# A change to a kernel

A Trainium2 kernel in raw Bass. Each change is traced through the code before it is run; then its result is given, and at the end why.

## The inputs

From the reference program:

~~~python
D_MODEL = 1024
BATCH = 1
SEQ = 512
DEPTH = 2
DEC_BATCH = 8
DEC_SEQ = 4
PAST_LEN = 1024
PAGE_SIZE = 128
HEAD_DIM = 64
N_HEADS_A = 8
N_KV_A = 2
KV_REP = N_HEADS_A // N_KV_A
WINDOW = 128
ROT_DIM = HEAD_DIM // 4
ROPE_THETA = 500000.0
ATTN_SCALE = HEAD_DIM ** -0.5
NEG_INF = -1e30
N_HEADS_B = 4
DK_B = 128
DV_B = 128
HGRN_CHUNK = 64
N_B_LAYERS = (DEPTH + 1) // 2
CONV_W = 31
N_KEYS = 128
N_EXPERTS = N_KEYS * N_KEYS
PEER_HEADS = 8
PEER_TOPK = 16
PEER_DKH = 128
PEER_BLOCK = 256
NORM_EPS = 1e-6
QA = N_HEADS_A * HEAD_DIM
KVA = N_KV_A * HEAD_DIM
QB = N_HEADS_B * DK_B
VB = N_HEADS_B * DV_B
IN0_SPLITS = (QA, QA + KVA, QA + 2 * KVA, QA + 2 * KVA + QB, QA + 2 * KVA + 2 * QB, QA + 2 * KVA + 2 * QB + VB)
IN0_WIDTH = QA + 2 * KVA + 2 * QB + 2 * VB
MIX0_WIDTH = QA + VB
kernel_name = 'hybrid_swa_hgrn2_conformer_peer_step'
_drawn_inputs = setup_inputs
def setup_inputs(seed: int = 0) -> dict:
    key = jax.random.key(seed)
    ks = jax.random.split(key, 26)
    f32 = jnp.float32
    nrm = lambda k, shape, scale: jax.random.normal(k, shape, f32) * scale
    return {
        'x_prompt': nrm(ks[0], (BATCH, SEQ, D_MODEL), 1.0),
        'x_sample': nrm(ks[1], (DEC_BATCH, DEC_SEQ, D_MODEL), 1.0),
        'cache_swa_k': nrm(ks[2], (DEC_BATCH, WINDOW, N_KV_A, HEAD_DIM), 1.0),
        'cache_swa_v': nrm(ks[3], (DEC_BATCH, WINDOW, N_KV_A, HEAD_DIM), 1.0),
        'state_hgrn': nrm(ks[4], (DEC_BATCH, N_HEADS_B, DK_B, DV_B), 0.5),
        'state_conv': nrm(ks[5], (DEC_BATCH, CONV_W - 1, D_MODEL), 0.5),
        'norm_mix_g': 1.0 + nrm(ks[6], (DEPTH, D_MODEL), 0.05),
        'norm_ffn_g': 1.0 + nrm(ks[7], (DEPTH, D_MODEL), 0.05),
        'w_in0': nrm(ks[8], (D_MODEL, IN0_WIDTH), D_MODEL ** -0.5),
        'attn_q_norm_g': 1.0 + nrm(ks[9], (HEAD_DIM,), 0.05),
        'attn_k_norm_g': 1.0 + nrm(ks[10], (HEAD_DIM,), 0.05),
        'attn_sinks': nrm(ks[11], (N_HEADS_A,), 0.5),
        'hgrn_lb': nrm(ks[12], (N_B_LAYERS + 1, QB), 0.5),
        'hgrn_o_norm_g': 1.0 + nrm(ks[13], (DV_B,), 0.05),
        'w_out0': nrm(ks[14], (MIX0_WIDTH, D_MODEL), MIX0_WIDTH ** -0.5),
        'conv_w_pw1': nrm(ks[15], (D_MODEL, 2 * D_MODEL), D_MODEL ** -0.5),
        'conv_b_pw1': nrm(ks[16], (2 * D_MODEL,), 0.02),
        'conv_w_dw': nrm(ks[17], (CONV_W, D_MODEL), CONV_W ** -0.5),
        'conv_b_dw': nrm(ks[18], (D_MODEL,), 0.02),
        'conv_ln_g': 1.0 + nrm(ks[19], (D_MODEL,), 0.05),
        'conv_ln_b': nrm(ks[20], (D_MODEL,), 0.02),
        'conv_w_pw2': nrm(ks[21], (D_MODEL, D_MODEL), D_MODEL ** -0.5),
        'peer_w_q': nrm(ks[22], (DEPTH, D_MODEL, PEER_HEADS * 2 * PEER_DKH), D_MODEL ** -0.5),
        'peer_keys': nrm(ks[23], (DEPTH, PEER_HEADS, 2, N_KEYS, PEER_DKH), PEER_DKH ** -0.5),
        'peer_u': nrm(ks[24], (DEPTH, N_EXPERTS, D_MODEL), D_MODEL ** -0.5),
        'peer_v': nrm(ks[25], (DEPTH, N_EXPERTS, D_MODEL), PEER_HEADS ** -0.5),
    }
def setup_inputs(seed=0):
    import zlib
    import numpy as np
    out = dict(_drawn_inputs(seed))
    spreads = {}
    factors = {'attn_sinks': 4.58, 'conv_b_pw1': 2.703, 'conv_ln_b': 3.026}
    for name, (base, spread) in spreads.items():
        noise = np.random.default_rng([zlib.crc32(name.encode()), seed]).standard_normal(out[name].shape)
        drawn = base * np.exp(spread * noise) if base else spread * noise
        out[name] = __import__('jax').numpy.asarray(drawn.astype(out[name].dtype))
    for name, factor in factors.items():
        out[name] = (out[name] * factor).astype(out[name].dtype)
    return out
~~~

## The kernel

This version passes the check below. Parts that the changes do not touch are left out, as marked.

~~~python
from contextlib import ExitStack
import concourse.bass as bass
from concourse import mybir
F32 = mybir.dt.float32
F32R = mybir.dt.float32r
U32 = mybir.dt.uint32
ALU = mybir.AluOpType
ACT = mybir.ActivationFunctionType
X = mybir.AxisListType.X
P = 128
D = 1024
KC = D // P
NP, NS, SB, ST = 512, 32, 8, 4
NT = NP + NS
# ... lines 15 to 142 left out
MC = {"blk": (0, 128), "rot": (128, 128), "band": (256, 256), "band0": (512, 256), "dec": (768, 132),
# ... lines 144 to 146 left out
def build(nc, xT, stream, utab, vtab, params, consts, mconsts, reset, keysT, kcacheT, vcache, kvcache_n, state_h, convT,
          yT, kwin_p, vwin_p, hs_p, cb_p, kwin_s, vwin_s, hs_s, cb_s):
    ctx = ExitStack()
    with ctx:
        def sb(name, shape, dt=F32, where=ctx):
            return where.enter_context(nc.sbuf_tensor(name, shape, dt))
        def sem(name):
            return ctx.enter_context(nc.semaphore(name))
# ... lines 155 to 194 left out
        with ExitStack() as z:
            gates = sb("gates", [P, 16, NT], F32, z)
            hf_mix = gates[:, 0:8, :]
            zq = sb("zq", [P, 5, NT], F32, z)
            krp = sb("krp", [P, P + NT], F32, z)
            krz = sb("krz", [P, 2, P + NT], F32, z)
# ... lines 201 to 221 left out
        sm = [scr1[:, 512 * i:512 * i + 512].rearrange("p (g k) -> p g k", g=2) for i in range(2)]
        pT = [scr1[:, 1024 + 512 * i:1536 + 512 * i].rearrange("p (a q) -> p a q", a=4) for i in range(2)]
        Sb = [scr1[:, o:o + 512].rearrange("p (h v) -> p h v", h=4) for o in (0, 1536)]
        krz1 = krz[:, :, :].rearrange("p g n -> p (g n)")
        Ssm = [a[:, o:o + 512].rearrange("p (h v) -> p h v", h=4)
               for a, o in ((scr1, 512), (scr1, 1024), (krz1, 0), (krz1, 512))]
        Snew = [state2[:, 0, :].rearrange("p (h v) -> p h v", h=4), state2[:, 1, :].rearrange("p (h v) -> p h v", h=4),
                vT[:, 0:512].rearrange("p (h v) -> p h v", h=4), krp[:, 0:512].rearrange("p (h v) -> p h v", h=4)]
# ... lines 230 to 294 left out
        PA, PB = psum[0:2], psum[2:4]
# ... lines 296 to 330 left out
        s_ev = sem("projection_evacuated")
# ... lines 332 to 335 left out
        V = nc.vector
        A = nc.scalar
        T = nc.tensor
# ... lines 339 to 346 left out
            def step(self, ins):
                self.done(ins)
                self.sync()
# ... lines 350 to 402 left out
                    for h in range(ND // 64):
                        if i == TILES_BEFORE[8 * h + 7] - 1:
                            write_gates(l, h)
            for t in range(T_EXP[0]):
                load(t)
            experts(0)
            for t in range(T_PW1, T_EXP[1]):
                load(t)
            experts(1)
        s_qsum = sem("qk_sum_done")
        s_qroot = sem("qk_root_ready")
        s_qn = sem("qk_normed")
        s_qrot = sem("qk_rotated")
        s_qr = sem("qk_roped")
        s_vt = sem("v_transposed")
        s_vev = sem("v_tokens_ready")
        s_pad = sem("pads_zeroed")
        s_s = sem("scores_done")
        s_sm = sem("masked_scores_ready")
        s_nm = sem("neg_max_ready")
        s_pe = sem("exps_ready")
        s_p = sem("probs_ready")
        s_t = sem("probs_transposed")
        s_pt = sem("probs_T_ready")
        s_o = sem("attn_done")
        s_oe = sem("attn_evacuated")
        s_dq = sem("decode_q_ready")
        s_dv = sem("decode_v_ready")
        s_dvt = sem("decode_v_transposed")
        s_ds = sem("decode_scores_done")
        s_dnm = sem("decode_neg_max_ready")
        s_de = sem("decode_exps_ready")
        s_dp = sem("decode_probs_ready")
        s_dt = sem("decode_probs_transposed")
        s_dpt = sem("decode_probs_T_ready")
        s_do = sem("decode_attn_done")
        s_dend = sem("decode_attn_stored")
        s_h = sem("hgrn_operands_ready")
        s_hd = sem("hgrn_dve_stage")
        s_lbx = sem("lower_bound_shifted")
        s_lb = sem("lower_bound_exps_ready")
        s_ha = sem("hgrn_act_stage")
        s_tr = sem("tile_k_v_transposed")
        s_vtile = sem("tile_v_ready")
        s_km = sem("chunk_k_ready")
        s_at = sem("tile_scores_done")
        s_am = sem("tile_scores_masked")
        s_oc = sem("chunk_out_done")
        s_oce = sem("tile_out_evacuated")
        s_kv = sem("chunk_kv_done")
        s_S = sem("state_updated")
        s_sl = [sem(f"sample_state_loaded{i}") for i in range(4)]
        s_so = [sem(f"sample_state_stored{i}") for i in range(4)]
        s_hsp = sem("prompt_state_stored")
        s_hsq = sem("head_squares_ready")
        s_hs = sem("head_sum_done")
        s_hr = sem("head_root_ready")
        s_mixf = sem("mixer_out_ready")
        s_sc = sem("key_scores_done")
        s_scf = sem("key_scores_read")
        s_gx = sem("gate_shifted")
        s_ge = sem("gate_exp_ready")
        s_sel = sem("selection_ready")
        s_selT = sem("selection_transposed")
        s_slT = sem("selection_T_ready")
        s_oh = sem("dve_onehots_ready")
        s_oha = sem("act_onehots_ready")
        s_ht = sem("lone_tokens_transposed")
        s_hx = sem("lone_tokens_ready")
        s_gi = sem("row_numbers_ready")
        s_row = [sem(f"row{i}_loaded") for i in range(ROW_SLOTS)]
        s_rd = sem("row_consumed")
        s_ag = sem("lone_gelu_ready")
        s_wv = sem("lone_weights_ready")
# ... lines 477 to 494 left out
        def wait_x(eng, n, k):
            if n == 1:
                eng.wait_ge(s_res, k + 1)
            elif n == 2:
# ... lines 499 to 509 left out
        def _(pe):
# ... lines 511 to 526 left out
                        pe.wait_ge(s_hl, 8 * H_EVENT[event] + k + 1)
                    for i, (w, h) in enumerate(((ring_hi, hh), (ring_hi, hl), (ring_lo, hh))):
                        for a in range(2):
                            m = T.matmul(PA[t % 2][:, a, 0:HALF], w[:, ring_slot(t), k * P:(k + 1) * P],
                                         h[:, k, a * HALF:(a + 1) * HALF],
                                         start=(k == 0 and i == 0), stop=(k == KC - 1 and i == 2))
                m.then_inc(s_used, 1)
            def qk_sum(j):
                pe.wait_ge(s_ev, j + 1)
                if j >= 1:
                    pe.wait_ge(s_qroot, j)
                for a in range(2):
                    m = T.matmul(PB[0][:, a, 0:HALF], mcc("blk"), sqz[j % 2][:, a * HALF:(a + 1) * HALF],
                                 start=True, stop=True)
                m.then_inc(s_qsum, 1)
            def qk_rot(j):
                pe.wait_ge(s_qn, j + 1)
                if j >= 1:
                    pe.wait_ge(s_qr, j)
                for a in range(2):
                    m = T.matmul(PB[1][:, a, 0:HALF], mcc("rot"), zq[:, j, a * HALF:(a + 1) * HALF],
                                 start=True, stop=True)
                m.then_inc(s_qrot, 1)
            def kv_tokens():
                pe.wait_ge(s_qr, 5)
                pe.wait_ge(s_ev, 6)
                for b in range(NBLK):
                    T.transpose(PB[0][:, 0, b * P:(b + 1) * P], vT[:, b * P:(b + 1) * P], ident)
                T.transpose(PB[0][:, 1, 0:P], krp[:, NP:NP + P], ident)
                T.transpose(PB[0][0:NS, 1, P:2 * P], krp[:, P + NP:P + NT], ident)
                T.transpose(PB[0][0:NS, 1, 2 * P:3 * P], vT[:, NP:NT], ident).then_inc(s_vt, 1)
            def scores(u):
                blk, j = divmod(u, 4)
                if u >= 2:
                    pe.wait_ge(s_sm, u - 1)
                else:
                    pe.wait_ge(s_vev, 2)
                    pe.wait_ge(s_pad, 4)
                for g in range(2):
                    m = T.matmul(PB[0][:, u % 2, g * 256:(g + 1) * 256], zq[:, j, blk * P:(blk + 1) * P],
                                 krz[:, g, blk * P:blk * P + 256], start=True, stop=True)
                m.then_inc(s_s, 1)
            def p_transpose(u):
                pe.wait_ge(s_p, u + 1)
                if u >= 1:
                    pe.wait_ge(s_pt, u)
                for g in range(2):
                    for b in range(2):
                        m = T.transpose(PB[1][:, 0, (2 * g + b) * P:(2 * g + b + 1) * P],
                                        sm[u % 2][:, g, b * P:(b + 1) * P], ident)
                m.then_inc(s_t, 1)
            def pv(u):
                blk, j = divmod(u, 4)
                pe.wait_ge(s_pt, u + 1)
                if u >= 1:
                    pe.wait_ge(s_oe, u)
                for g in range(2):
                    for b in range(2):
                        m = T.matmul(PB[1][64 * g:64 * g + 64, 1, 0:P],
                                     vtok[:, blk + b, 64 * g:64 * g + 64], pT[u % 2][:, 2 * g + b, :],
                                     start=(b == 0), stop=(b == 1))
                m.then_inc(s_o, 1)
            def decode_scores():
                pe.wait_ge(s_dq, 1)
                pe.wait_ge(s_oe, 16)
                for b in range(SB):
                    m = T.transpose(PB[1][0:ST, b // 4, (b % 4) * P:(b % 4 + 1) * P],
                                    vT[:, NP + ST * b:NP + ST * b + ST], ident)
                m.then_inc(s_dvt, 1)
                for b in range(SB):
                    m = T.matmul(PB[0][32 * (b % 4):32 * (b % 4) + 32, b // 4, 0:WIN + ST],
                                 qbd[:, b, :, :, :].rearrange("p g r t -> p (g r t)"), kcat[:, b, :],
                                 start=True, stop=True)
                m.then_inc(s_ds, 1)
            def decode_transpose():
                pe.wait_ge(s_dv, 1)
                pe.wait_ge(s_dp, 1)
                for c in range(2):
# ... lines 605 to 608 left out
            def decode_values():
                pe.wait_ge(s_dpt, 1)
                for b in range(SB):
                    q = slice(32 * (b % 4), 32 * (b % 4) + 32)
# ... lines 613 to 617 left out
            def tile_scores(b):
# ... lines 619 to 624 left out
                for h in range(4):
                    m = T.transpose(PA[b % 2][0:R, 1, h * P:(h + 1) * P], gates[:, 12 + h, off:off + R], ident)
# ... lines 627 to 652 left out
            def chunk_out(s):
# ... lines 654 to 661 left out
                for h in range(4):
                    c = h * P + off - tb * P
                    m = T.matmul(PB[0][:, tb % 2, c:c + C], st[:, h, :], gates[:, 4 + h, off:off + C],
# ... lines 665 to 674 left out
            def retrieval(l):
                pe.wait_ge(s_keys, 16 * (l + 1))
                ev0 = N_IN + N_WQ * l
                for i in range(N_WQ + 1):
                    if i < N_WQ:
                        if i >= 2:
                            pe.wait_ge(s_ev, ev0 + i - 1)
                        proj(T_WQ[l] + i, i == 0, "n1" if l == 0 else "n3")
                    if i >= 1:
                        q = i - 1
                        pe.wait_ge(s_ev, ev0 + q + 1)
# ... lines 686 to 694 left out
            def lone_tokens(l):
                pe.wait_ge(s_ev, N_IN + N_WQ * (l + 1))
# ... lines 697 to 791 left out
            for m in range(N_IN):
                if m >= 2:
                    pe.wait_ge(s_ev, m - 1)
# ... lines 795 to 816 left out
            pe.wait_ge(s_ev, N_IN)
# ... lines 818 to 888 left out
        def _(act):
# ... lines 890 to 913 left out
            def evac(t, out, fn=ACT.Copy):
                act.wait_ge(s_used, t + 1)
                A.activation(tok2(out), both(PA[t % 2]), fn).then_inc(s_ev, 1)
            def attn_exp(u):
                b = u % 2
                act.wait_ge(s_nm, u + 1)
                for g in range(2):
                    ch.done(A.activation(sm[b][:, g, :], sm[b][:, g, :], ACT.Exp, bias=st8[:, b, 2 + g:3 + g],
# ... lines 922 to 929 left out
            def attn_out(u):
                blk, j = divmod(u, 4)
                act.wait_ge(s_o, u + 1)
                A.activation(zq[:, j, blk * P:(blk + 1) * P], PB[1][:, 1, 0:P], ACT.Copy)\
# ... lines 934 to 950 left out
            def retrieval(l):
                norm(1 if l == 0 else 3, range(T_WQ[l], T_WQ[l] + LOOK))
                for i in range(N_WQ):
# ... lines 954 to 958 left out
                    evac(t, qh[:, i % 2, :])
# ... lines 960 to 969 left out
            def experts(l):
                t0, b_e = T_EXP[l], NKEY * l
                def gelu(e):
# ... lines 973 to 976 left out
                    elif e >= ASLOT or l:
# ... lines 978 to 1028 left out
                for n in DENSE:
                    for q in range(16):
# ... lines 1031 to 1034 left out
                        elif n + 1 < NDB:
# ... lines 1036 to 1047 left out
                            w = P if b == 3 else ROWS4
                            act.wait_ge(s_rd, N_ROWS * l + (ROWS4 if b == 4 else ROWS4 + P))
                            A.activation(av[b][:, 0:w], av[b][:, 0:w], ACT.Gelu).then_inc(s_ag, 1)
                act.wait_ge(s_used, t0 + N_EXP)
                act.wait_ge(s_rd, N_ROWS * (l + 1))
                for c in (0, 2):
                    A.activation(ysb[:, c, :].rearrange("p (a n) -> p a n", a=2), psum[c][:, :, :], ACT.Copy)\
                        .then_inc(s_yev, 1)
            act.dma_start(con[:], consts).then_inc(s_con, 16)
            for k in range(1, KC, 2):
                act.dma_start(xt[:, k, :], xT[k * P:(k + 1) * P, :]).then_inc(s_x[k], 16)
            act.dma_start(par[:], params).then_inc(s_par, 16)
            act.wait_ge(s_eps, 1)
            for k in range(KC):
                act.wait_ge(s_x[k], 16)
                A.activation(HF[0][:, k, :], xt[:, k, :], ACT.Square).then_inc(s_sq, 1)
            act.dma_start(mc[:], mconsts).then_inc(s_mc, 16)
            act.dma_start(kwin_s[:, 0:WIN - ST, :], kvcache_n[0, :, ST:WIN, :]).then_inc(s_out, 16)
            act.dma_start(vwin_s[:, 0:WIN - ST, :], kvcache_n[1, :, ST:WIN, :]).then_inc(s_out, 16)
            for t in range(IN_LOOK):
                hi(t)
            norm(0)
            for m in range(N_IN):
                if m + IN_LOOK < N_IN:
                    hi(m + IN_LOOK)
                if m < 5:
                    act.wait_ge(s_used, m + 1)
                    if m >= 2:
                        act.wait_ge(s_qsum, m - 1)
                    ch.done(A.activation(tok2(zq[:, m, :]), both(PA[m % 2]), ACT.Copy))
                    A.activation(tok2(sqz[m % 2]), both(PA[m % 2]), ACT.Square).then_inc(s_ev, 1)
                elif m == 5:
                    evac(m, vT[:, :])
                elif m < 10:
                    act.wait_ge(s_used, m + 1)
                    ch.done(A.activation(tok2(hT1[:, m - 6, :]), both(PA[m % 2]), ACT.Sigmoid))
                    A.activation(tok2(hK[:, m - 6, :]), both(PA[m % 2]), ACT.Sigmoid, scale=-1.0).then_inc(s_ev, 1)
                elif m < 18:
                    evac(m, gates[:, m - 6, :], ACT.Silu)
                else:
                    evac(m, gates[:, m - 6, :])
                if 1 <= m <= 5:
                    act.wait_ge(s_qsum, m)
                    if m >= 2:
                        act.wait_ge(s_qn, m - 1)
                    A.activation(tok2(rt), both(PB[0]), ACT.Sqrt, bias=eps, scale=1.0 / HD).then_inc(s_qroot, 1)
                if m == 6:
                    act.wait_ge(s_lbx, 2)
                    A.activation(small[:, 28:36], small[:, 16:24], ACT.Exp).then_inc(s_lb, 1)
                if m == 7:
                    act.wait_ge(s_vt, 1)
                    A.activation(vtok[:, 1:5, :], PB[0][:, 0, :].rearrange("p (b f) -> p b f", b=4), ACT.Copy)\
                        .then_inc(s_vev, 1)
                    ch.done(A.activation(kvo[:, 0, :], PB[0][:, 1, 0:P], ACT.Copy))
                    A.activation(kvo[0:NS, 1:3, :],
                                 PB[0][0:NS, 1, P:3 * P].rearrange("p (i f) -> p i f", i=2), ACT.Copy)\
                        .then_inc(s_vev, 1)
                    act.wait_ge(s_vev, 2)
                    ch.sync()
                    act.dma_start(kwin_p, kvo[:, 0, :]).then_inc(s_out, 16)
                    act.dma_start(vwin_p, vtok[:, 4, :]).then_inc(s_out, 16)
                    act.dma_start(kwin_s[:, WIN - ST:WIN, :], kvo[0:NS, 1, :]).then_inc(s_out, 16)
                    act.dma_start(vwin_s[:, WIN - ST:WIN, :], kvo[0:NS, 2, :]).then_inc(s_out, 16)
                if m >= 8:
                    for u in (2 * (m - 8), 2 * (m - 8) + 1):
                        if u < 16:
                            attn_exp(u)
                        if 0 <= u - 2 < 16:
                            attn_pT(u - 2)
                        if 0 <= u - 3 < 16:
                            attn_out(u - 3)
                if m == 11:
                    act.wait_ge(s_hd, 1)
                    A.activation(hT1[:, :, :], hT1[:, :, :], ACT.Ln).then_inc(s_ha, 1)
                if m == 14:
                    act.wait_ge(s_hd, 2)
                    A.activation(hQ1[:, :, :], hT1[:, :, :], ACT.Exp).then_inc(s_ha, 1)
                    A.activation(hK1[:, :, :], hT1[:, :, :], ACT.Exp, scale=-1.0).then_inc(s_ha, 1)
                if m == 16:
                    act.wait_ge(s_ha, 3)
                    A.activation(hT1[:, :, :], gates[:, 0:4, :], ACT.Exp).then_inc(s_ha, 1)
                    ch.done(A.activation(
                        hD[:, :, 0:NPC], gates[:, 0:4, 0:NP].rearrange("p h (c t) -> p h c t", t=CL)[:, :, :, CL - 1],
                        ACT.Exp))
                    A.activation(hD[:, :, NPC:NCH],
                                 gates[:, 0:4, NP:NT].rearrange("p h (c t) -> p h c t", t=ST)[:, :, :, ST - 1],
# ... lines 1134 to 1155 left out
            for g in range(2):
                r = slice(64 * g, 64 * g + 64)
                o = PB[1][r, 1, 0:256].rearrange("p (b g r t) -> p g r b t", b=8, g=2, r=4)[:, g]
                A.activation(zq[r, 0:4, NP:NT].rearrange("p r (b t) -> p r b t", b=8), o, ACT.Copy)\
                    .then_inc(s_dend, 1)
            act.wait_ge(s_used, N_IN)
            def tile_out(b):
                R = ROWS[b]
                act.wait_ge(s_oc, END[b])
                A.activation(hO[:, :, b * P:b * P + R],
                             PB[0][:, b % 2, :].rearrange("p (h t) -> p h t", h=4)[:, :, 0:R], ACT.Copy)\
                    .then_inc(s_oce, 1)
            def squares(i):
                a, b = HPART[i]
                act.wait_ge(s_oce, NBLK + i)
                for h in range(4):
                    A.activation(hK[:, h, a:b], hO[:, h, a:b], ACT.Square).then_inc(s_hsq, 1)
            def head_root(i, h):
                a, b = HPART[i]
                act.wait_ge(s_hs, 4 * i + h + 1)
                A.activation(hQ1[:, h, a:b], PA[1][:, h % 2, 0:b - a], ACT.Sqrt, bias=eps, scale=1.0 / P)\
                    .then_inc(s_hr, 1)
            for s in range(NCH):
                b, c = TILE_OF[s], s - FIRST[TILE_OF[s]]
                R = ROWS[b]
                if c == 0:
                    act.wait_ge(s_tr, b + 1)
                    if b >= 2:
                        act.wait_ge(s_oc, END[b - 2])
                    A.activation(vt[b % 2][0:R, :, :],
                                 PA[b % 2][0:R, 1, :].rearrange("p (h f) -> p h f", h=4), ACT.Copy)\
                        .then_inc(s_vtile, 1)
                if s >= 2:
                    act.wait_ge(s_kv, s - 1)
                A.activation(km[s % 2][0:R, :, :], PA[b % 2][0:R, 0, :].rearrange("p (h f) -> p h f", h=4),
                             ACT.Copy, scale=mcc("rows" if b < NBLK else "rows_s")[0:R, c:c + 1])\
                    .then_inc(s_km, 1)
                if s == 0:
                    act.wait_ge(s_dend, 2)
                if 1 <= s <= 4:
                    A.activation(hh[:, s - 1, :], zq[:, s - 1, :], ACT.Copy).then_inc(s_hh, 1)
                if s == 6:
                    hi(T_OUT)
                if c == 1 and b >= 1:
                    tile_out(b - 1)
                if c == 1 and b == NBLK:
                    squares(0)
                if s - NPC >= 4:
                    head_root(0, s - NPC - 4)
            tile_out(NTILE - 1)
            squares(1)
            for h in range(4):
                head_root(1, h)
            act.wait_ge(s_kv, NCH)
            act.wait_ge(s_at, NTILE)
            act.wait_ge(s_S, NCH + 1)
            for i in range(2):
                act.wait_ge(s_so[i], 16 * (SB // 4))
            for t in range(T_OUT + 1, T_OUT + 3):
                hi(t)
            for h in range(4):
                act.wait_ge(s_mixf, 4 + h + 1)
                A.activation(hh[:, 4 + h, :], hO[:, h, :], ACT.Copy).then_inc(s_hh, 1)
            act.wait_ge(s_hl, 16)
            for i in range(3, N_OUT):
                hi(T_OUT + i)
            retrieval(0)
            experts(0)
            for t in range(T_PW1, T_PW1 + 2):
                hi(t)
            norm(2, range(T_PW1 + 2, T_PW1 + LOOK))
            for i in range(16):
                if T_PW1 + LOOK + i < T_PW2 + 2:
                    hi(T_PW1 + LOOK + i)
                if i % 2:
                    m = i // 2
                    act.wait_ge(s_used, T_PW1 + i + 1)
                    if m >= 2:
                        act.wait_ge(s_u, 3 * (m - 1))
                    A.activation(tok2(sg[:, m % 2, :]), both(PA[(T_PW1 + i) % 2]), ACT.Sigmoid,
                                 bias=pc("b1", 8 + m)).then_inc(s_sg, 1)
# ... lines 1237 to 1256 left out
            for k in range(KC):
                act.wait_ge(s_ln, k + 1)
                A.activation(cv[:, k, :], cv[:, k, :], ACT.Silu, bias=pc("lnb", k)).then_inc(s_si, 1)
                if k:
                    act.wait_ge(s_si, k)
                    A.activation(hh[:, k - 1, :], cv[:, k - 1, :], ACT.Copy).then_inc(s_hh, 1)
            act.wait_ge(s_si, KC)
            A.activation(hh[:, KC - 1, :], cv[:, KC - 1, :], ACT.Copy).then_inc(s_hh, 1)
            for t in range(T_PW2 + 2, T_PW2 + KC):
                hi(t)
            act.wait_ge(s_out, 16 * 15)
            retrieval(1)
            experts(1)
            for k in range(KC):
                act.wait_ge(s_ya, (KC + 1) + k + 2)
                act.dma_start(yT[k * P:(k + 1) * P, :], xt[:, k, :]).then_inc(s_out, 16)
            act.wait_ge(s_out, 16 * (2 + 4 + 9 + KC))
        @block.vector
        def _(dve):
            ch = Chain(dve, s_v)
            def norm(n):
                dve.wait_ge(s_root, n + 1)
                ch.step(V.reciprocal(root[:, :], root[:, :]))
                for k in range(KC + 2):
                    if k < KC:
                        V.scalar_tensor_tensor(out=HF[n][:, k, :], in0=xt[:, k, :], scalar=pc(GN[n], k),
                                               in1=root[:, :], op0=ALU.mult, op1=ALU.mult).then_inc(s_hf, 1)
                    if k >= 2:
                        lo_parts([HF[n][:, k - 2, :]], f"n{n}", k - 2)
            def lo_parts(src, event, k0=0):
                for k, a in enumerate(src):
                    dve.wait_ge(s_hh, 8 * H_EVENT[event] + k0 + k + 1)
                    V.tensor_tensor(hl[:, k0 + k, :], a, hh[:, k0 + k, :].bitcast(F32), ALU.subtract)\
                        .then_inc(s_hl, 1)
            def softmax_a(u):
                b = u % 2
                blk, j = divmod(u, 4)
                dve.wait_ge(s_s, u + 1)
                if u >= 2:
                    dve.wait_ge(s_t, u - 1)
                mask = mcc("band0" if blk == 0 else "band")
                V.scalar_tensor_tensor(out=sm[b], in0=PB[0][:, b, :].rearrange("p (g k) -> p g k", g=2),
                                       scalar=SCALE, in1=mask.unsqueeze(1).to_broadcast([P, 2, 256]),
                                       op0=ALU.mult, op1=ALU.add).then_inc(s_sm, 1)
                dve.wait_ge(s_sm, u + 1)
                ch.step(V.tensor_reduce(st8[:, b, 0:2], sm[b], X, ALU.max))
                ch.step(V.tensor_tensor(st8[:, b, 0:2], st8[:, b, 0:2], pc("sink", 2 * j, 2), ALU.max))
                ch.step(V.tensor_scalar(st8[:, b, 2:4], st8[:, b, 0:2], -1.0, None, ALU.mult))
                V.tensor_tensor(st8[:, b, 4:6], pc("sink", 2 * j, 2), st8[:, b, 2:4], ALU.add).then_inc(s_nm, 1)
            def softmax_b(u):
                b = u % 2
                dve.wait_ge(s_pe, u + 1)
                ch.step(V.tensor_tensor(st8[:, b, 10:12], st8[:, b, 6:8], st8[:, b, 8:10], ALU.add))
                ch.step(V.reciprocal(st8[:, b, 12:14], st8[:, b, 10:12]))
                ch.step(V.tensor_scalar(sm[b][:, 0, :], sm[b][:, 0, :], st8[:, b, 12:13], None, ALU.mult))
                V.tensor_scalar(sm[b][:, 1, :], sm[b][:, 1, :], st8[:, b, 13:14], None, ALU.mult).then_inc(s_p, 1)
            def retrieval(l):
                norm(1 if l == 0 else 3)
                for q in range(N_WQ + 1):
                    if q < N_WQ:
                        dve.wait_ge(s_sc, N_WQ * l + q + 1)
                        src = [PB[q % 2][:, 0, n * P:(n + 1) * P] for n in range(NBLK)]
                        val = [sv[:, n, q, :] for n in range(NBLK)]
                        idx = [si[:, n, q, :] for n in range(NBLK)]
                    else:
                        src = [PB[0][:, 1, u * P:(u + 1) * P] for u in range(4)]
                        val = [sv[:, NBLK, u, :] for u in range(4)]
                        idx = [si[:, NBLK, u, :] for u in range(4)]
                    tmp = [sc2[:, n, :] for n in range(4)]
                    for n in range(4):
                        ch.done(V.max(val[n][:, 0:8], src[n]))
                    ch.sync()
                    for n in range(4):
                        ch.done(V.max_index(idx[n][:, 0:8], val[n][:, 0:8], src[n]))
                    for n in range(4):
                        m = V.match_replace(out=tmp[n], in_to_replace=val[n][:, 0:8], in_values=src[n],
                                            imm_value=-3e38)
                        if n < 3:
                            ch.done(m)
                    m.then_inc(s_scf, 1)
# ... lines 1337 to 1360 left out
            def select_pair(j, part):
# ... lines 1362 to 1367 left out
                elif part == 1:
# ... lines 1369 to 1381 left out
                elif part == 2:
# ... lines 1383 to 1424 left out
            def select(l, i, part):
# ... lines 1426 to 1433 left out
                elif part == 1:
                    for h in range(H):
                        ch.done(V.max(fv[:, h, 0:8], cand[:, h, :]))
                elif part == 2:
# ... lines 1438 to 1441 left out
                elif part == 3:
                    for h in range(H):
                        ch.done(V.max(fv[:, h, 8:16], cand2[:, h, :]))
                elif part == 4:
# ... lines 1446 to 1448 left out
                elif part == 5:
                    ch.done(V.tensor_copy(pos[:, 0:H, :], fi[:, 0:H, :]))
                elif part in (6, 9, 12):
# ... lines 1452 to 1459 left out
                elif part in (7, 10, 13):
# ... lines 1461 to 1489 left out
            def experts(l):
# ... lines 1491 to 1511 left out
                def row(i):
# ... lines 1513 to 1525 left out
                    elif j == 0:
# ... lines 1527 to 1546 left out
                        g = 16 * n + q
                        onehots(l, n, q)
                        if g == 0:
                            tile_step(FRONT - 1)
                        if n + 1 < NDB:
                            for part in SEL_AT.get(q, ()):
                                select(l, n + 1, part)
                        if n + 1 == NDB and q >= 1:
                            for part in (2 * q - 2, 2 * q - 1):
                                select(l, NDB + part // NPART, part % NPART)
                        if g >= 2:
                            for m in range(TILES_AFTER[g - 2]):
                                tile_step(TILES_BEFORE[g - 2] + m)
                n_row = 0
                for i in range(TILES_BEFORE[-2], N_EXP):
                    tile_step(i)
                    if i >= AHEAD - 1 and tile_at(i + 1)[1]:
                        gated_lo(V_SEQ[tile_at(i + 1)[2]])
                    while n_row < rows_by(i):
                        row(n_row)
                        n_row += 1
                    if i >= AHEAD - 3 and tile_at(i + 3)[1]:
                        gate(V_SEQ[tile_at(i + 3)[2]])
                dve.wait_ge(s_used, t0 + N_EXP)
                dve.wait_ge(s_rd, N_ROWS * (l + 1))
                V.tensor_copy(ysb[:, 1, :].rearrange("p (a n) -> p a n", a=2), psum[1][:, :, :]).then_inc(s_ydv, 1)
                dve.wait_ge(s_yt, (KC + 1) * l + 1)
                V.tensor_tensor(xt[:, :, NP:NT], xt[:, :, NP:NT],
                                PB[1][:, 0, 0:NS * KC].rearrange("p (k t) -> p k t", k=KC), ALU.add).then_inc(s_ya, 1)
                for k in range(KC):
                    dve.wait_ge(s_yt, (KC + 1) * l + k + 2)
                    V.tensor_tensor(xt[:, k, 0:NP], xt[:, k, 0:NP], y_bank(k), ALU.add).then_inc(s_ya, 1)
            V.memset(small[:], 0.0).then_inc(s_v, 1)
            ch.n += 1
            ch.sync()
            V.memset(small[:, 0:1], EPS).then_inc(s_eps, 1)
            V.memset(krp[:, 0:P], 0.0).then_inc(s_pad, 1)
            ch.step(V.memset(krz[:, :, :], 0.0))
            V.memset(vtok[:, 0, :], 0.0).then_inc(s_pad, 1)
            dve.wait_ge(s_par, 16)
            for k in range(KC):
                dve.wait_ge(s_x[k], 16)
            norm(0)
            lb = small[:, 8:12]
            oml = small[:, 12:16]
            ch.step(V.tensor_tensor(small[:, 24:28], pc("lb1", 0, 4), pc("lb0", 0, 4), ALU.max))
            V.tensor_tensor(small[:, 16:20], pc("lb0", 0, 4), small[:, 24:28], ALU.subtract).then_inc(s_lbx, 1)
            V.tensor_tensor(small[:, 20:24], pc("lb1", 0, 4), small[:, 24:28], ALU.subtract).then_inc(s_lbx, 1)
            dve.wait_ge(s_mc, 16)
            for m in range(1, 7):
                if m <= 5:
                    j = m - 1
                    dve.wait_ge(s_qroot, j + 1)
                    ch.step(V.reciprocal(rt, rt))
                    V.scalar_tensor_tensor(out=zq[:, j, :], in0=zq[:, j, :], scalar=pc("gq" if j < 4 else "gk"),
                                           in1=rt, op0=ALU.mult, op1=ALU.mult).then_inc(s_qn, 1)
                if m >= 2:
                    j = m - 2
                    dve.wait_ge(s_qrot, j + 1)
                    ch.done(V.tensor_tensor(tok2(rt2), both(PB[1]), tok2(mcc("sin")), ALU.mult))
                    ch.step(V.tensor_tensor(zq[:, j, :], zq[:, j, :], mcc("cos"), ALU.mult))
                    out = zq[:, j, :] if j < 4 else krp[:, P:P + NT]
                    V.tensor_tensor(out, zq[:, j, :], rt2, ALU.add).then_inc(s_qr, 1)
            dve.wait_ge(s_qr, 5)
            for g in range(2):
                r = slice(64 * g, 64 * g + 64)
                V.tensor_copy(krz[r, g, P:P + NT], krp[r, P:P + NT]).then_inc(s_pad, 1)
            def views(a, i=None):
                out = []
                for h in range(4):
                    for lo, hi_, C in ((0, NP, CL), (NP, NT, ST)):
                        v = a[:, h, lo:hi_].rearrange("p (c t) -> p c t", t=C)
                        if i is not None:
                            m = (C // 2 - 1) if i == "mid" else C - 1
                            v = v[:, :, m:m + 1].to_broadcast([P, (hi_ - lo) // C, C])
                        out.append(v)
                return out
            b = gates[:, 0:4, :]
            def hgrn_part(u):
                if u == 3:
                    dve.wait_ge(s_lb, 1)
                    ch.step(V.tensor_tensor(small[:, 24:28], small[:, 28:32], small[:, 32:36], ALU.add))
                    ch.step(V.reciprocal(small[:, 24:28], small[:, 24:28]))
                    ch.step(V.tensor_tensor(lb, small[:, 28:32], small[:, 24:28], ALU.mult))
                    ch.step(V.tensor_scalar(oml, lb, -1.0, 1.0, ALU.mult, ALU.add))
                elif u == 5:
                    dve.wait_ge(s_ev, 10)
                    for h in range(4):
                        m = V.tensor_scalar(hT1[:, h, :], hT1[:, h, :], oml[:, h:h + 1], lb[:, h:h + 1],
                                            ALU.mult, ALU.add)
                        if h < 3:
                            ch.done(m)
                    m.then_inc(s_hd, 1)
                elif u == 6:
                    for h in range(4):
                        ch.done(V.tensor_scalar(hK[:, h, :], hK[:, h, :], oml[:, h:h + 1], None, ALU.mult))
                elif u == 8:
                    dve.wait_ge(s_ha, 1)
                    dve.wait_ge(s_reset, 16)
                    for h in range(2):
                        ch.done(V.tensor_tensor_scan(gates[:, h, :], resm, hT1[:, h, :], 0.0, ALU.mult, ALU.add))
                elif u == 9:
                    for h in range(2, 4):
                        ch.done(V.tensor_tensor_scan(gates[:, h, :], resm, hT1[:, h, :], 0.0, ALU.mult, ALU.add))
                elif u == 10:
                    ch.sync()
                    for o, i0, i1 in zip(views(hT1), views(b), views(b, "mid")):
                        ch.done(V.tensor_tensor(o, i0, i1, ALU.subtract))
                elif u == 11:
                    ch.sync()
                    V.tensor_scalar(hT1[:, :, :], hT1[:, :, :], -80.0, 80.0, ALU.max, ALU.min).then_inc(s_hd, 1)
                elif u == 14:
                    dve.wait_ge(s_ev, 14)
                    dve.wait_ge(s_ha, 2)
                    ch.done(V.tensor_tensor(hQ1[:, :, :], gates[:, 4:8, :], hQ1[:, :, :], ALU.mult))
                elif u == 15:
                    ch.sync()
                    dve.wait_ge(s_ha, 3)
                    ch.done(V.tensor_tensor(hK1[:, :, :], hK[:, :, :], hK1[:, :, :], ALU.mult))
            for u in range(17):
                if u < 16:
                    softmax_a(u)
                if u >= 1:
                    softmax_b(u - 1)
                hgrn_part(u)
            ch.sync()
            dve.wait_ge(s_ha, 4)
            ch.step(V.tensor_tensor(gates[:, 4:8, :], gates[:, 4:8, :], hT1[:, :, :], ALU.mult))
            parts = list(zip(views(hT1), views(b, "last"), views(b)))
            for o, i0, i1 in parts[:-1]:
                ch.done(V.tensor_tensor(o, i0, i1, ALU.subtract))
            ch.sync()
            V.tensor_tensor(parts[-1][0], parts[-1][1], parts[-1][2], ALU.subtract).then_inc(s_hd, 1)
            dve.wait_ge(s_dload, 32)
            dve.wait_ge(s_o, 16)
            ch.step(V.memset(qbd[:, :, :, :, :], 0.0))
            ch.done(V.tensor_copy(kcat[:, :, WIN:WIN + ST], krp[:, P + NP:P + NT].rearrange("p (b t) -> p b t", b=SB)))
            for g in range(2):
                r = slice(64 * g, 64 * g + 64)
                for j in range(4):
                    ch.done(V.tensor_copy(qbd[r, :, g, j, :], zq[r, j, NP:NT].rearrange("p (b t) -> p b t", b=SB)))
            ch.sync()
            V.memset(small[:, 2:3], 0.0).then_inc(s_dq, 1)
            dve.wait_ge(s_ds, 1)
            ch.step(V.scalar_tensor_tensor(out=pd[:, :, :], in0=PB[0][:, :, 0:WIN + ST], scalar=SCALE,
                                           in1=mcc("dec").unsqueeze(1).to_broadcast([P, 2, WIN + ST]),
                                           op0=ALU.mult, op1=ALU.add))
            st = st8[:, 0, :]
            ch.step(V.tensor_reduce(st[:, 0:2], pd[:, :, :], X, ALU.max))
            ch.step(V.tensor_scalar(st[:, 0:2], st[:, 0:2], pc("sinkd"), None, ALU.max))
            ch.step(V.tensor_scalar(st[:, 2:4], st[:, 0:2], -1.0, None, ALU.mult))
            V.tensor_scalar(st[:, 4:6], st[:, 2:4], pc("sinkd"), None, ALU.add).then_inc(s_dnm, 1)
            dve.wait_ge(s_de, 1)
            ch.step(V.tensor_tensor(st[:, 10:12], st[:, 6:8], st[:, 8:10], ALU.add))
            ch.step(V.reciprocal(st[:, 12:14], st[:, 10:12]))
            ch.step(V.tensor_scalar(pd[:, 0, :], pd[:, 0, :], st[:, 12:13], None, ALU.mult))
            V.tensor_scalar(pd[:, 1, :], pd[:, 1, :], st[:, 13:14], None, ALU.mult).then_inc(s_dp, 1)
            dve.wait_ge(s_ha, 6)
            ch.step(V.tensor_tensor(hK[:, :, :], hK[:, :, :], hT1[:, :, :], ALU.mult))
            dve.wait_ge(s_used, N_IN)
            for a in am:
                ch.done(V.memset(a, 0.0))
            ch.sync()
            dve.wait_ge(s_do, 1)
            V.memset(Sb[0], 0.0).then_inc(s_S, 1)
            V.memset(small[:, 4:5], 0.0).then_inc(s_h, 1)
            def mask(b):
                R = ROWS[b]
                dve.wait_ge(s_at, b + 1)
                if b >= 2:
                    dve.wait_ge(s_oc, FIRST[b - 2] + 1)
                if b == NBLK:
                    ch.step(V.memset(am[b % 2][0:R, :, 0:R], 0.0))
                tri = mcc("tri" if b < NBLK else "tri_s")[0:R, :].bitcast(U32)
                V.copy_predicated(am[b % 2][0:R, :, 0:R], tri.unsqueeze(1).to_broadcast([R, 4, R]),
                                  PB[0][0:R, b % 2, :].rearrange("p (h t) -> p h t", h=4)[:, :, 0:R])\
                    .then_inc(s_am, 1)
            def head_norm(i, h):
                a, b = HPART[i]
                root_h, out = hQ1[:, h, a:b], hO[:, h, a:b]
                dve.wait_ge(s_hr, 4 * i + h + 1)
                ch.step(V.reciprocal(root_h, root_h))
                ch.step(V.scalar_tensor_tensor(out=out, in0=out, scalar=pc("og"), in1=root_h,
                                               op0=ALU.mult, op1=ALU.mult))
                V.tensor_tensor(out, out, gates[:, 8 + h, a:b], ALU.mult).then_inc(s_mixf, 1)
            mask(0)
            for s in range(1, NCH + 1):
                if s >= 1:
                    q = s - 1
                    bq = q - NPC
                    dve.wait_ge(s_kv, q + 1)
                    src = Sb[q % 2] if bq < 0 else Ssm[bq % 4]
                    dst = Sb[(q + 1) % 2] if bq < 0 else Snew[bq % 4]
                    if bq >= 4:
                        dve.wait_ge(s_so[bq % 4], 16 * (bq // 4))
                    elif bq >= 0:
                        dve.wait_ge(s_sl[bq % 4], 16)
                    if bq >= 4:
                        dve.wait_ge(s_sl[bq % 4], 32)
                    if bq < 0 and q >= 1:
                        dve.wait_ge(s_oc, q)
                        dve.wait_ge(s_S, q + 1)
                    for h in range(4):
                        m = V.scalar_tensor_tensor(out=dst[:, h, :], in0=src[:, h, :], scalar=hD[:, h, q:q + 1],
                                                   in1=PB[1][:, q % 2, h * P:(h + 1) * P],
                                                   op0=ALU.mult, op1=ALU.add)
                    m.then_inc(s_S, 1)
                    if 4 <= q < 8:
                        lo_parts([zq[:, q - 4, :]], "mix", q - 4)
                    if q < NPC and q == FIRST[TILE_OF[q]] + 2:
                        mask(TILE_OF[q] + 1)
                    if bq >= 4:
                        head_norm(0, bq - 4)
            for h in range(4):
                head_norm(1, h)
            lo_parts([hO[:, h, :] for h in range(4)], "mix", 4)
            def residual(t0, base):
# ... lines 1764 to 2014 left out
~~~

## The check

Each version is built for the chip and then run in the instruction-level simulator with its race detector on. The run must end, and the outputs must be finite and agree with the reference within bounds. A version can fail by a data race, a semaphore race, a deadlock, NaN or inf, wrong values, a read of memory that it has not written, or a refusal by the build. The simulator fills memory that was never written with NaN and refuses most reads of bytes that still belong to an earlier tile.

## Change 1, to the kernel above

~~~diff
--- before.py
+++ after.py
@@ -561,10 +561,11 @@
                     pe.wait_ge(s_sm, u - 1)
                 else:
                     pe.wait_ge(s_vev, 2)
-                    pe.wait_ge(s_pad, 4)
+                    pe.wait_ge(s_pad, 2)
                 for g in range(2):
-                    m = T.matmul(PB[0][:, u % 2, g * 256:(g + 1) * 256], zq[:, j, blk * P:(blk + 1) * P],
-                                 krz[:, g, blk * P:blk * P + 256], start=True, stop=True)
+                    r = slice(64 * g, 64 * g + 64)
+                    m = T.matmul(PB[0][:, g, 256 * (u % 2):256 * (u % 2) + 256], zq[r, j, blk * P:(blk + 1) * P],
+                                 krp[r, blk * P:blk * P + 256], start=True, stop=True)
                 m.then_inc(s_s, 1)
             def p_transpose(u):
                 pe.wait_ge(s_p, u + 1)
@@ -1295,7 +1296,7 @@
                 if u >= 2:
                     dve.wait_ge(s_t, u - 1)
                 mask = mcc("band0" if blk == 0 else "band")
-                V.scalar_tensor_tensor(out=sm[b], in0=PB[0][:, b, :].rearrange("p (g k) -> p g k", g=2),
+                V.scalar_tensor_tensor(out=sm[b], in0=PB[0][:, :, 256 * b:256 * b + 256],
                                        scalar=SCALE, in1=mask.unsqueeze(1).to_broadcast([P, 2, 256]),
                                        op0=ALU.mult, op1=ALU.add).then_inc(s_sm, 1)
                 dve.wait_ge(s_sm, u + 1)
@@ -1581,7 +1582,6 @@
             ch.sync()
             V.memset(small[:, 0:1], EPS).then_inc(s_eps, 1)
             V.memset(krp[:, 0:P], 0.0).then_inc(s_pad, 1)
-            ch.step(V.memset(krz[:, :, :], 0.0))
             V.memset(vtok[:, 0, :], 0.0).then_inc(s_pad, 1)
             dve.wait_ge(s_par, 16)
             for k in range(KC):
@@ -1608,9 +1608,6 @@
                     out = zq[:, j, :] if j < 4 else krp[:, P:P + NT]
                     V.tensor_tensor(out, zq[:, j, :], rt2, ALU.add).then_inc(s_qr, 1)
             dve.wait_ge(s_qr, 5)
-            for g in range(2):
-                r = slice(64 * g, 64 * g + 64)
-                V.tensor_copy(krz[r, g, P:P + NT], krp[r, P:P + NT]).then_inc(s_pad, 1)
             def views(a, i=None):
                 out = []
                 for h in range(4):
~~~

### Trace

1. The diff, hunk by hunk.
- Hunk 1, `scores(u)` on TensorE: the wait on `s_pad` goes from 4 to 2. The matmul reads `zq[r, j, ...]` and `krp[r, ...]` on 64 partitions, where it read all 128 partitions of `zq` and `krz`. The output moves from `PB[0][:, u % 2, g*256:...]` to `PB[0][:, g, 256*(u % 2):...]`.
- Hunk 2, `softmax_a(u)` on VectorE: `in0` becomes `PB[0][:, :, 256*b:256*b+256]`, both banks.
- Hunk 3: the `krz` memset and its `ch.step` are removed.
- Hunk 4: the two copies `krp` to `krz` are removed, with two `s_pad` increments.

2. Geometry of `PB[0]`. The lines `PB[0][:, 0, b * P:(b + 1) * P]` for four blocks and `PB[0][:, b % 2, :].rearrange(..., h=4)` give shape [128, 2, 512] fp32. Each middle index holds 512 fp32 values, 2 KiB per partition, which is one bank. The declaration of `psum` is left out. Old layout: trip u owns bank `u % 2` and both groups sit inside it. New layout: group g owns bank g and trip u owns a column half of both banks.

3. The values. The old matmul contracted over 128 partitions against `krz[:, g]`, which held `krp` on partitions 64g..64g+63 and zeros elsewhere. The new one contracts over those 64 partitions alone, so the sum is the same. For u = 0, columns 0:256 of `krp` are read: the pad 0:128 and block 0. For u = 15, blk = 3, columns 384:640 lie inside P + NT = 672. `in0` has shape [128, 2, 256] indexed by g, matching `sm[b]`. The arithmetic is unchanged.

4. Legality of the operands. `zq[r]` and `krp[r]` both start at partition 0 for g = 0 and 64 for g = 1, and the output starts at PSUM partition 0 with 128 partitions. The Trainium skill, "TensorE: Matmul & The Clock Gate", states that the row position comes from the operands' start partition, at 0/32/64/96. Both fit. The two matmuls are different row tiles, and they write banks 0 and 1, so they do not meet in one bank within a trip. Across trips bank g is always written by row tile g. The VectorE instruction still has one PSUM input. Each matmul has `start=True, stop=True`, so clearing the written-bits of the bank harms no open group; the data of the other half stays.

5. The count on `s_pad`. Before: two memsets plus two copies, 4. After: `V.memset(krp[:, 0:P], 0.0).then_inc(s_pad, 1)` and `V.memset(vtok[:, 0, :], 0.0).then_inc(s_pad, 1)`, 2. The wait for 2 is met only by both, and the semaphore ends at 2.

6. Do the reads of `krp` and `zq` stay ordered without the copies? `krp[:, P:P + NT]` is written by the add for j = 4, which brings `s_qr` to 5. `kv_tokens` opens with `pe.wait_ge(s_qr, 5)`, its last transpose increments `s_vt`, ScalarE waits `s_vt` ≥ 1 and then raises `s_vev` to 2, and `scores(0)` waits `pe.wait_ge(s_vev, 2)`. That chain places all five rope results before the first score matmul, and also the evacuation of `PB[0]` by ScalarE. The later overwrite of `krp[:, 0:512]` through `Snew` comes on VectorE after `dve.wait_ge(s_s, 16)` in `softmax_a(15)`. Closed.

7. The removed memset. Its `ch.step` waited for the memset itself; the neighbours write `krp` and `vtok`, which are disjoint from each other. `krz` lives on as `Ssm[2]` and `Ssm[3]`, read after `dve.wait_ge(s_sl[bq % 4], 16)`, a state load. The lines of that load are left out. `dve.wait_ge(s_qr, 5)` remains in place.

8. The bank handover between TensorE and VectorE. The writer waits `pe.wait_ge(s_sm, u - 1)` for u ≥ 2. The reader waits `dve.wait_ge(s_s, u + 1)` and increments `s_sm` on completion, so `s_sm` = n means reads 0..n−1 are done. Does anything keep the read of trip u apart from the write of trip u + 1?
- u = 0: writes banks 0 and 1, columns 0:256; `s_s` becomes 1.
- u = 1: takes the `else` branch, waits only `s_vev` ≥ 2 and `s_pad` ≥ 2, both met. It writes banks 0 and 1, columns 256:512. `softmax_a(0)` is released by `s_s` ≥ 1 and reads banks 0 and 1, columns 0:256. No wait joins the two.
- u = 2: waits `s_sm` ≥ 1, read 0 only. It writes columns 0:256 of both banks while `softmax_a(1)` may read columns 256:512.
- u = 8: waits `s_sm` ≥ 7, reads 0..6. Read 7 is open against it.
- u = 15: waits `s_sm` ≥ 14, reads 0..13. Read 14 is open against it.
In the old layout read u−1 sat in the other bank, which made `u - 1` enough. Now all 128 partitions of both banks are shared.

9. Could another wait on TensorE close the gap? The lines that call `scores`, `p_transpose` and `pv` are left out. The candidate is `pe.wait_ge(s_p, u + 1)` in `p_transpose(u)`. On VectorE the loop issues `softmax_a(u)` and then `softmax_b(u - 1)`, so `s_p` reaches 1 only after `softmax_a(1)`, which waits `s_s` ≥ 2. Hence `scores(1)` must be issued before `p_transpose(0)`, or the passing kernel would hang. `pv(0)` needs `s_pt` ≥ 1, later still. On the printed lines nothing ahead of `scores(1)` depends on `s_sm` ≥ 1, so the pair of step 8 for u = 1 is unordered.

10. Do disjoint columns make it safe? The Trainium skill, "PSUM — Partial Sum Buffer", states that two engines on the same bank and quadrant collide even at different addresses, that the hardware does not arbitrate, and that the guard must be by bank. A TensorE write to `PB[0][:, g, 256:512]` beside a VectorE read of `PB[0][:, g, 0:256]` is that case, in every quadrant.

11. Weighing. Values, counts, operand rules and first writes hold by steps 3 to 7, and no wait became unsatisfiable. The missing order in steps 8 to 10 is in the program on every schedule, first between `scores(1)` and the masked read of `softmax_a(0)`. The remaining doubt is whether the detector judges this pair by bank or by byte; the check lists a PSUM bank conflict among data races. The forecast is a data race, a bank conflict on `PB[0]`.

Verdict before the run: it fails with a data race (chance of passing: 14 in 100).

### Result

The version failed with a data race.

~~~text
PsumBankConflict: PSUM bank conflict (core 0): DVE READ(bank2) and the earlier PE WRITE(bank2) both use PSUM bank 4, partitions 0-31, and nothing orders them: the earlier instruction is PE instruction #478 and engine DVE is only synchronized with PE instructions through #477.
Prior Instruction I-2805 :  PE Matmult wait:S[pads_zeroed]>=2 out=[dt.float32@bank2_set+256:[[1024, 128], [1, 256]]] in=[dt.float32@krp_set:[[672, 64], [1, 256]], dt.float32@zq_set+544:[[2720, 64], [1, 128]]] start_tensor_calc=True stop_tensor_calc=True tile_size=(64, 128) tile_position=(0, 0) 
Current Instruction I-26245 : DVE TensorScalarPtr wait:S[scores_done]>=1 out=[dt.float32@scr_set:[[2176, 128], [1, 512]]] in=[dt.float32@bank2_set:[[1024, 128], [512, 2], [1, 256]], 0.125, dt.float32@mc_set+512:[[2164, 128], [0, 2], [1, 256]]] op0=AluOpType.mult reverse0=False op1=AluOpType.add reverse1=False apply_transpose=False is_tensor_scalar_addr=False is_scalar_tensor_tensor=True is_tensor_tensor_scan=False negate_second_output=False  update:S[masked_scores_ready]++1
~~~

## Trying a fix

Step 8 found this fault. PE #478 is the g = 0 matmul of `scores(1)` (`bank2_set+256`), and the DVE read is `softmax_a(0)`, whose `scores_done` ≥ 1 covers PE through #477. Both use PSUM bank 4. The write must wait for read u - 1.

~~~diff
--- before.py
+++ after.py
@@ -558,6 +558,6 @@
             def scores(u):
                 blk, j = divmod(u, 4)
-                if u >= 2:
-                    pe.wait_ge(s_sm, u - 1)
+                if u >= 1:
+                    pe.wait_ge(s_sm, u)
                 else:
                     pe.wait_ge(s_vev, 2)
~~~

`scores(u)` now waits until reads 0 to u - 1 of both banks are done; `scores(0)` keeps its old waits. One bank per row tile stays. The new risk is deadlock: `softmax_a(u - 1)` waits `s_t` ≥ u - 2, so `p_transpose(u - 3)` must be issued before `scores(u)`. The calls are left out, but the interleaving on ScalarE makes that order likely. A left-out user of `krz` or `s_pad` is a smaller doubt. Chance of passing: 87 in 100.

The patched version passed the check.

The run confirms that the order on `PB[0]` is restored in the simulator, without deadlock; the patched version was not run on a chip. The patch cures the fault and keeps the 64-partition matmuls and the removal of `krz` from the scores. It gives up the overlap of `scores(u)` with the masked read of `softmax_a(u - 1)`. The forecast guessed the left-out order of the TensorE calls.

## Why change 1 failed

The Trainium skill, "PSUM — Partial Sum Buffer", decides the case: two engines on one bank and quadrant must be ordered even at disjoint columns. Before the change, neighbouring trips used different banks, so `pe.wait_ge(s_sm, u - 1)` covered read u - 2, the previous user of the bank. That page records an error status and wrong data for colliding readers, so a chip would be harmed whenever the two overlap.

The trace in hindsight. Step 8 decided it with its u = 1 line, and step 10 supplied the bank rule. One clause of step 11 is false on the printed text: the check as printed names a data race but lists no PSUM bank conflict; only the result shows that such a conflict counts as one. Step 2 inferred the bank geometry without the `psum` declaration, and the pattern in the message bears it out. Step 9 argued the TensorE order around left-out lines; the consecutive instruction numbers in the message agree with it. The doubt of step 11 is settled: the detector judges by bank. The message confirms step 4's tile position for g = 0. The values of step 3 and the count of step 5 stand in the patched version, which passed with both kept; so does the reuse of `krz` in step 7, which rested on a left-out load. The later pairs of step 8 are not in the message, and whether the `s_p` wait in `p_transpose` would have closed them depends on the left-out TensorE order; the patched version orders them by `s_sm` directly.

To carry over. When a PSUM double buffer is re-laid from one bank per trip to column halves of shared banks, recount the writer's wait by bank and quadrant: a wait that covers only read u − 2 leaves read u − 1 open where it uses the same bank and quadrant, unless another wait orders it.
